# Opening phase reworked: memory activations and the first six key-projection weight blocks packed into one streamed tensor, sum of squares taken from the stream, three early accumulators moved to the second PSUM pool

A Trainium2 kernel in Tile, reviewed for correctness before it was run.

## The reference

~~~python
import math
import jax, jax.numpy as jnp
from jax import lax
import numpy as np
D_MODEL = 2048
BATCH = 1
SEQ = 256
DEPTH = 1
N_MEM = 256
CONV_WIDTH = D_MODEL // 2
CONV_K = 3
HG_HEADS = 8
HG_KEY_DIM = 128
HG_VAL_DIM = D_MODEL // 2 // HG_HEADS
HG_FWIDTH = HG_HEADS * HG_KEY_DIM
HG_VWIDTH = HG_HEADS * HG_VAL_DIM
HG_CHUNK = 64
LOG_TINY = 1e-30
MEM_HEADS = 4
MEM_HEAD_DIM = D_MODEL // 2 // MEM_HEADS
MEM_WIDTH = MEM_HEADS * MEM_HEAD_DIM
BRANCH_WIDTH = D_MODEL // 2
N_BRANCH = 3
FFN_DIM = 256 * (-(-8 * D_MODEL // (3 * 256)))
RMS_EPS = 1e-6
IN_SPLITS = [CONV_WIDTH, CONV_WIDTH, CONV_WIDTH,
             HG_FWIDTH, HG_FWIDTH, HG_VWIDTH, HG_VWIDTH,
             MEM_WIDTH,
             D_MODEL, D_MODEL, D_MODEL]
N_IN = sum(IN_SPLITS)
kernel_name = 'hybrid_conv_hgrn2_memxattn_block'
def rms_norm(x, w):
    xf = x.astype(jnp.float32)
    y = xf * lax.rsqrt(jnp.mean(xf * xf, axis=-1, keepdims=True) + RMS_EPS)
    return (y * w.astype(jnp.float32)).astype(x.dtype)
def causal_dwconv3(u, w):
    s = u.shape[1]
    up = jnp.pad(u, ((0, 0), (CONV_K - 1, 0), (0, 0)))
    return up[:, :s] * w[0] + up[:, 1:s + 1] * w[1] + up[:, 2:] * w[2]
def hgrn2_chunked(q, k, v, log_f):
    bsz, s, h, dk = q.shape
    dv = v.shape[-1]
    n = s // HG_CHUNK
    def chunks(a):
        a = a.astype(jnp.float32).reshape(bsz, n, HG_CHUNK, h, a.shape[-1])
        return jnp.moveaxis(a, 1, 0)
    qc, kc, vc = chunks(q), chunks(k), chunks(v)
    bc = jnp.cumsum(chunks(log_f), axis=2)
    mask = jnp.tril(jnp.ones((HG_CHUNK, HG_CHUNK), dtype=bool))[None, :, :, None, None]
    def step(state, inp):
        qi, ki, vi, bi = inp
        o_inter = jnp.einsum('bchk,bhkv->bchv', qi * jnp.exp(bi), state)
        diff = bi[:, :, None] - bi[:, None, :]
        decay = jnp.where(mask, jnp.exp(jnp.minimum(diff, 0.0)), 0.0)
        scores = jnp.einsum('bihk,bijhk,bjhk->bhij', qi, decay, ki)
        o_intra = jnp.einsum('bhij,bjhv->bihv', scores, vi)
        b_last = bi[:, -1]
        k_to_end = ki * jnp.exp(b_last[:, None] - bi)
        state = jnp.exp(b_last)[..., None] * state + jnp.einsum('bjhk,bjhv->bhkv', k_to_end, vi)
        return state, o_inter + o_intra
    s0 = jnp.zeros((bsz, h, dk, dv), jnp.float32)
    _, o = lax.scan(step, s0, (qc, kc, vc, bc))
    return jnp.moveaxis(o, 0, 1).reshape(bsz, s, h, dv)
def setup_inputs(seed: int = 0) -> dict:
    key = jax.random.key(seed)
    ks = jax.random.split(key, 20)
    def nrm(k, shape, scale):
        return jax.random.normal(k, shape, jnp.float32) * scale
    def gain(k):
        return 1.0 + nrm(k, (DEPTH, D_MODEL), 0.02)
    return {
        'x': nrm(ks[0], (BATCH, SEQ, D_MODEL), 1.0),
        'mem': nrm(ks[1], (BATCH, N_MEM, D_MODEL), 1.0),
        'w_in': nrm(ks[2], (DEPTH, D_MODEL, N_IN), D_MODEL ** -0.5),
        'conv_mix_w': nrm(ks[3], (DEPTH, CONV_K, CONV_WIDTH), CONV_K ** -0.5),
        'hg_lower_bounds': nrm(ks[4], (DEPTH, HG_FWIDTH), 0.1),
        'hg_norm_w': 1.0 + nrm(ks[5], (DEPTH, HG_VWIDTH), 0.02),
        'w_mem_kv': nrm(ks[6], (DEPTH, D_MODEL, 2 * MEM_WIDTH), D_MODEL ** -0.5),
        'w_branch': nrm(ks[7], (DEPTH, N_BRANCH, BRANCH_WIDTH, D_MODEL), BRANCH_WIDTH ** -0.5),
        'w_out': nrm(ks[8], (DEPTH, D_MODEL, D_MODEL), D_MODEL ** -0.5),
        'norm_mix_pre': gain(ks[9]),
        'norm_mix_post': gain(ks[10]),
        'norm_mem': gain(ks[11]),
        'norm_ffn_pre': gain(ks[12]),
        'norm_ffn_post': gain(ks[13]),
        'w_ffn_up': nrm(ks[14], (DEPTH, D_MODEL, 2 * FFN_DIM), D_MODEL ** -0.5),
        'conv_ffn_w': nrm(ks[15], (DEPTH, CONV_K, FFN_DIM), CONV_K ** -0.5),
        'conv_ffn_b': nrm(ks[16], (DEPTH, FFN_DIM), 0.01),
        'w_ffn_down': nrm(ks[17], (DEPTH, FFN_DIM, D_MODEL), FFN_DIM ** -0.5),
    }
def reference(x, mem, w_in, conv_mix_w, hg_lower_bounds, hg_norm_w, w_mem_kv, w_branch, w_out,
              norm_mix_pre, norm_mix_post, norm_mem, norm_ffn_pre, norm_ffn_post,
              w_ffn_up, conv_ffn_w, conv_ffn_b, w_ffn_down):
    bsz, s, _ = x.shape
    dt = x.dtype
    lb_soft = jax.nn.softmax(hg_lower_bounds.astype(jnp.float32), axis=0)
    lb_all = jnp.cumsum(lb_soft, axis=0) - lb_soft[0]
    split_idx = list(np.cumsum(IN_SPLITS)[:-1])
    for l in range(DEPTH):
        h = rms_norm(x, norm_mix_pre[l])
        proj = jnp.einsum('bsd,dn->bsn', h, w_in[l])
        (cb, cc, cv, hq, hf, hi, hg, mq, ga, gb, gm) = jnp.split(proj, split_idx, axis=-1)
        y_a = cb * causal_dwconv3(cc * cv, conv_mix_w[l])
        q = jax.nn.silu(hq).reshape(bsz, s, HG_HEADS, HG_KEY_DIM) * (HG_KEY_DIM ** -0.5)
        lb = jnp.clip(lb_all[l], 0.0, 1.0).reshape(HG_HEADS, HG_KEY_DIM)
        zf = hf.astype(jnp.float32).reshape(bsz, s, HG_HEADS, HG_KEY_DIM)
        log_f = jnp.logaddexp(jnp.log(lb + LOG_TINY), jnp.log1p(-lb) + jax.nn.log_sigmoid(zf))
        k = -jnp.expm1(log_f)
        vin = hi.reshape(bsz, s, HG_HEADS, HG_VAL_DIM)
        o = hgrn2_chunked(q, k, vin, log_f)
        o = o * lax.rsqrt(jnp.mean(o * o, axis=-1, keepdims=True) + RMS_EPS)
        o = o * hg_norm_w[l].astype(jnp.float32).reshape(HG_HEADS, HG_VAL_DIM)
        y_b = (o.reshape(bsz, s, HG_VWIDTH) * jax.nn.silu(hg.astype(jnp.float32))).astype(dt)
        mh = rms_norm(mem, norm_mem[l])
        mk, mv = jnp.split(jnp.einsum('bmd,dn->bmn', mh, w_mem_kv[l]), 2, axis=-1)
        qh = mq.reshape(bsz, s, MEM_HEADS, MEM_HEAD_DIM)
        kh = mk.reshape(bsz, N_MEM, MEM_HEADS, MEM_HEAD_DIM)
        vh = mv.reshape(bsz, N_MEM, MEM_HEADS, MEM_HEAD_DIM)
        sc = jnp.einsum('bshd,bmhd->bhsm', qh, kh).astype(jnp.float32) * (MEM_HEAD_DIM ** -0.5)
        p = jax.nn.softmax(sc, axis=-1).astype(dt)
        y_m = jnp.einsum('bhsm,bmhd->bshd', p, vh).reshape(bsz, s, MEM_WIDTH)
        merged = (jax.nn.sigmoid(ga) * jnp.einsum('bsc,cd->bsd', y_a, w_branch[l, 0])
                  + jax.nn.sigmoid(gb) * jnp.einsum('bsc,cd->bsd', y_b, w_branch[l, 1])
                  + jax.nn.sigmoid(gm) * jnp.einsum('bsc,cd->bsd', y_m, w_branch[l, 2]))
        mix_out = jnp.einsum('bsd,de->bse', merged, w_out[l])
        x = x + rms_norm(mix_out, norm_mix_post[l])
        h2 = rms_norm(x, norm_ffn_pre[l])
        up_g, up_v = jnp.split(jnp.einsum('bsd,df->bsf', h2, w_ffn_up[l]), 2, axis=-1)
        act = jax.nn.gelu(causal_dwconv3(up_g, conv_ffn_w[l]) + conv_ffn_b[l], approximate=True) * up_v
        ffn_out = jnp.einsum('bsf,fd->bsd', act, w_ffn_down[l])
        x = x + rms_norm(ffn_out, norm_ffn_post[l])
    return x
_drawn_inputs = setup_inputs
def setup_inputs(seed=0):
    import zlib
    import numpy as np
    out = dict(_drawn_inputs(seed))
    spreads = {}
    factors = {'hg_norm_w': 27.154,
     'norm_mix_post': 3.478,
     'norm_mem': 8.0,
     'norm_ffn_pre': 3.504,
     'norm_ffn_post': 16.631,
     'conv_ffn_b': 24.296}
    for name, (base, spread) in spreads.items():
        noise = np.random.default_rng([zlib.crc32(name.encode()), seed]).standard_normal(out[name].shape)
        drawn = base * np.exp(spread * noise) if base else spread * noise
        out[name] = __import__('jax').numpy.asarray(drawn.astype(out[name].dtype))
    for name, factor in factors.items():
        out[name] = (out[name] * factor).astype(out[name].dtype)
    return out
~~~

## The kernel before

This version passed the check below.

~~~python
from collections import deque
from contextlib import ExitStack
import concourse.bass as bass
import concourse.tile as tile
from concourse import mybir
from concourse.masks import make_identity
from concourse._compat import with_exitstack
F32 = mybir.dt.float32
F32R = mybir.dt.float32r
U8 = mybir.dt.uint8
AF = mybir.ActivationFunctionType
ALU = mybir.AluOpType
AX = mybir.AxisListType
P = 128
D = 2048
T = 256
KT = D // P
DEPTH = 1
NH = 8
HG = 2
MH = 4
FFN = 5632
FT = FFN // P
EPS = 1e-6
WARM = 16
TINY = 1e-30
COLS = {}
_n = 0
for _name, _w in (("g_pre", 16), ("g_mem", 16), ("g_ffn", 16), ("g_post", 16), ("g_fpost", 16),
                  ("hg_norm", 8), ("conv", 24), ("lbl", 8 * DEPTH), ("fconv", 3 * FT), ("fbias", FT)):
    COLS[_name] = _n
    _n += _w
NCOL = _n
class TJob:
    def __init__(self, act, nkt, done, pre=None):
        self.act, self.nkt, self.done, self.pre = act, nkt, done, pre
        self.ps = None
class NJob:
    def __init__(self, act, nkt, done, pre=None, defer=0):
        self.act, self.nkt, self.done, self.pre, self.defer = act, nkt, done, pre, defer
        self.ps = None
@with_exitstack
def block_kernel(ctx: ExitStack, tc: tile.TileContext, xT, memT, cols, wkvT, wkvN, winT, winN, wbr, wout, wup, wdown, grow, xN, w0, masks, out):
    nc = tc.nc
    outer = ctx.enter_context(tc.tile_pool(name="outer", bufs=1))
    wpool = ctx.enter_context(tc.tile_pool(name="wpool", bufs=1))
    tmp = ctx.enter_context(tc.tile_pool(name="tmp", bufs=1))
    pacc = ctx.enter_context(tc.tile_pool(name="pacc", bufs=4, space=bass.MemoryType.PSUM))
    psm = ctx.enter_context(tc.tile_pool(name="psm", bufs=4, space=bass.MemoryType.PSUM))
    phase1 = ExitStack()
    ph = phase1.enter_context(tc.tile_pool(name="ph", bufs=1))
    def small():
        return psm.tile([P, 512], F32, name="sm", tag="sm")
    def t256(name="t256", bufs=6):
        return tmp.tile([P, T], F32, name=name, tag="t256", bufs=bufs)
    col_sb = outer.tile([P, NCOL], F32, name="col_sb")
    def col(name, i):
        c = COLS[name] + i
        return col_sb[:, c:c + 1]
    def split(dst, src):
        nc.scalar.copy(dst[:, 0:T], src)
        nc.vector.tensor_tensor(dst[:, T:2 * T], src, dst[:, 0:T], op=ALU.subtract)
    def split_scaled(dst, src, g):
        nc.scalar.activation(dst[:, 0:T], src, AF.Copy, scale=g)
        nc.vector.scalar_tensor_tensor(dst[:, T:2 * T], src, g, dst[:, 0:T], op0=ALU.mult, op1=ALU.subtract)
    def rstd_from(dst, ps_sum, n):
        nc.scalar.activation(dst, ps_sum, AF.Ln, bias=eps_c[0:dst.shape[0]], scale=1.0 / n)
        nc.scalar.activation(dst, dst, AF.Exp, scale=-0.5)
    def rstd_refined(dst, ps_sum, n, t):
        v = t
        nc.vector.tensor_scalar(v, ps_sum, 1.0 / n, EPS, op0=ALU.mult, op1=ALU.add)
        rstd_from(dst, ps_sum, n)
        nc.vector.tensor_tensor(v, v, dst, op=ALU.mult)
        nc.vector.tensor_tensor(v, v, dst, op=ALU.mult)
        nc.vector.tensor_scalar(v, v, -0.5, 1.5, op0=ALU.mult, op1=ALU.add)
        nc.vector.tensor_tensor(dst, dst, v, op=ALU.mult)
    def gather(ps, rstd=None, name="ev"):
        o = t256(name)
        nc.scalar.copy(o, ps[:, T:2 * T])
        nc.vector.tensor_tensor(o, ps[:, 0:T], o, op=ALU.add)
        if rstd is not None:
            nc.vector.tensor_tensor(o, o, rstd, op=ALU.mult)
        return o
    queue = deque()
    def bg(n):
        while n > 0 and queue:
            try:
                next(queue[0][1])
                n -= 1
            except StopIteration:
                queue.popleft()
    def drain(tag):
        while any(t == tag for t, _ in queue):
            bg(1)
    st = {}
    mem_sb = ph.tile([P, KT, T], F32, name="mem_sb", tag="s16")
    nc.sync.dma_start(col_sb, cols)
    tc.keep_in_program_order(nc.scalar.preload_act_table_set("natural_log_exp_and_others"))
    eps_c = outer.tile([P, 1], F32, name="eps_c")
    nc.vector.memset(eps_c, EPS)
    ones = outer.tile([P, P], F32, name="ones")
    nc.vector.memset(ones, 1.0)
    inv128 = outer.tile([P, 2], F32, name="inv128")
    nc.vector.memset(inv128, 1.0 / P)
    ident = outer.tile([P, P], F32, name="ident")
    make_identity(nc, ident)
    warm = small()
    for _ in range(WARM):
        nc.tensor.matmul(warm[:, 0:P], lhsT=ones, rhs=ones, start=True, stop=True)
    def sum_squares(src, dst):
        q = ph.tile([P, 2, 4, T], F32, name="sq", tag="hgw")
        for c in range(4):
            nc.scalar.square(q[:, min(c, 1)], src[:, 4 * c:4 * c + 4])
            if c:
                nc.vector.tensor_tensor(q[:, 0], q[:, 0], q[:, 1], op=ALU.add)
            yield
        nc.vector.tensor_tensor(q[:, 0, 0:2], q[:, 0, 0:2], q[:, 0, 2:4], op=ALU.add)
        nc.vector.tensor_tensor(dst, q[:, 0, 0], q[:, 0, 1], op=ALU.add)
    def rstd_of(acc, dst, n=D):
        ps = small()
        nc.tensor.matmul(ps[:, 0:T], lhsT=ones, rhs=acc, start=True, stop=True)
        rstd_refined(dst, ps[:, 0:T], n, acc)
    def rstd_cols(rstd, dst):
        ps = small()
        for tt in range(2):
            nc.tensor.matmul(ps[:, 2 * tt:2 * tt + 2], lhsT=rstd[:, tt * P:(tt + 1) * P], rhs=inv128, start=True, stop=True)
        nc.vector.tensor_copy(dst, ps[:, 0:4])
    def start_norm(key, tag, pool):
        a = pool.tile([P, KT, 2 * T], F32R, name=f"a_{key}", tag=tag)
        rs = outer.tile([P, T], F32, name=f"rs_{key}", tag="rs_" + key)
        rc = outer.tile([P, 4], F32, name=f"rc_{key}")
        st["a_" + key], st["rs_" + key], st["rc_" + key] = a, rs, rc
    def norm_operand(src, gname, key):
        for kt in range(KT):
            split_scaled(st["a_" + key][:, kt], src[:, kt], col(gname, kt))
            yield
    def norm_scale(src, key):
        rs, rc = st["rs_" + key], st["rc_" + key]
        acc = tmp.tile([P, T], F32, name="sqacc", tag="sqacc", bufs=2)
        yield from sum_squares(src, acc)
        rstd_of(acc, rs)
        rstd_cols(rs, rc)
        yield
    start_norm("mem", "b32", ph)
    mem_split = norm_operand(mem_sb, "g_mem", "mem")
    def load_x():
        x_sb = ph.tile([P, KT, T], F32, name="x_sb", tag="y16")
        for c in range(4):
            nc.sync.dma_start(x_sb[:, 4 * c:4 * c + 4], xT[:, 4 * c:4 * c + 4])
            yield
        start_norm("x", "a32", outer)
        yield from norm_operand(x_sb, "g_pre", "x")
        yield from norm_scale(x_sb, "x")
    def constants():
        mask = ph.tile([P, 1280], U8, name="mask")
        for lo, hi in ((0, 640), (640, 1280)):
            m = ph.tile([P, 640], F32, name="maskf", tag="Q")
            nc.sync.dma_start(m, masks[:, lo:hi])
            nc.vector.tensor_copy(mask[:, lo:hi], m)
            yield
        st["mask0"], st["mask"] = mask[:, 0:128], mask[:, 128:].rearrange("p (l c) -> p l c", l=3)
        lb3 = [col_sb[:, COLS["lbl"] + 8 * d:COLS["lbl"] + 8 * (d + 1)] for d in range(DEPTH)]
        c8 = lambda n: outer.tile([P, NH], F32, name=n)
        mx, e, tot, lb = c8("lb_mx"), [c8(f"lb_e{d}") for d in range(DEPTH)], c8("lb_tot"), c8("lb")
        nc.vector.tensor_copy(mx, lb3[0])
        for d in range(1, DEPTH):
            nc.vector.tensor_tensor(mx, mx, lb3[d], op=ALU.max)
        for d in range(DEPTH):
            nc.vector.tensor_tensor(e[d], lb3[d], mx, op=ALU.subtract)
            nc.scalar.activation(e[d], e[d], AF.Exp)
            if d == 0:
                nc.vector.tensor_copy(tot, e[d])
            else:
                nc.vector.tensor_tensor(tot, tot, e[d], op=ALU.add)
        nc.vector.reciprocal(tot, tot)
        nc.vector.tensor_tensor(e[0], e[0], tot, op=ALU.mult)
        nc.vector.tensor_tensor(lb, e[0], e[0], op=ALU.subtract)
        nc.vector.tensor_scalar(lb, lb, 0.0, 1.0, op0=ALU.max, op1=ALU.min)
        om, l1p, la, dl = c8("one_m_lb"), c8("l1p"), c8("la"), c8("dl")
        nc.vector.tensor_scalar(om, lb, -1.0, 1.0, op0=ALU.mult, op1=ALU.add)
        nc.scalar.activation(l1p, om, AF.Ln)
        nc.vector.tensor_scalar(la, lb, TINY, 1e15, op0=ALU.add, op1=ALU.mult)
        nc.scalar.activation(la, la, AF.Ln)
        nc.vector.tensor_scalar(la, la, -34.538776394910684, None, op0=ALU.add)
        nc.vector.tensor_tensor(dl, l1p, la, op=ALU.subtract)
        nc.vector.tensor_scalar(om, om, float(P) ** -0.5, None, op0=ALU.mult)
        st["om"], st["l1p"], st["la"], st["dl"] = om, l1p, la, dl
        yield
    def k_done(i):
        def f(ps):
            if i == 0:
                st["kT"] = outer.tile([P, 8, 2 * T], F32R, name="kT", tag="c16")
            split(st["kT"][:, i], gather(ps, st["rs_mem"]))
        return f
    def mv_done(cg):
        def f(ps, tt):
            if cg == 0 and tt == 0:
                st["mv"] = ph.tile([P, 2, 2, 1024], F32R, name="mv", tag="s16")
                queue.append(("x", load_x()))
                queue.append(("const", constants()))
            cs, rc = slice(cg * 512, (cg + 1) * 512), st["rc_mem"][:, 2 * tt:2 * tt + 1]
            hi, lo = st["mv"][:, 0, tt, cs], st["mv"][:, 1, tt, cs]
            nc.scalar.activation(hi, ps, AF.Copy, scale=rc)
            nc.vector.scalar_tensor_tensor(lo, ps, rc, hi, op0=ALU.mult, op1=ALU.subtract)
        return f
    def hv_done(cg):
        def f(ps, tt):
            nc.scalar.activation(hg_v()[:, tt, cg * 512:(cg + 1) * 512], ps, AF.Copy, scale=st["rc_x"][:, 2 * tt:2 * tt + 1])
        return f
    def q_done(i):
        def f(ps):
            if i % 2 == 0:
                st["mq"] = ph.tile([P, 2, 2 * T], F32R, name="mq", tag="mq")
            split(st["mq"][:, i % 2], gather(ps, st["rs_x"]))
            if i % 2 == 1:
                queue.append(("attn", attend(i // 2, st["mq"])))
        return f
    def attend(h, q):
        if h == 0:
            st["ym"] = ph.tile([P, 8, 2 * T], F32R, name="ym", tag="y16")
        kT, v, ym = st["kT"], st["mv"], st["ym"]
        scale = 1.0 / 16.0
        ptp = small()
        for s in range(2):
            sc = small()
            for kt in range(2):
                for n, (ql, kl) in enumerate(((0, 0), (0, T), (T, 0))):
                    nc.tensor.matmul(sc[:, 0:T], lhsT=q[:, kt, ql + s * P:ql + (s + 1) * P], rhs=kT[:, 2 * h + kt, kl:kl + T],
                                     start=kt == 0 and n == 0, stop=kt == 1 and n == 2)
            mx = tmp.tile([P, 3], F32, name="mx", tag="mx", bufs=4)
            nc.vector.tensor_reduce(mx[:, 0:1], sc[:, 0:T], axis=AX.X, op=ALU.max)
            nc.vector.tensor_scalar(mx[:, 0:1], mx[:, 0:1], -scale, None, op0=ALU.mult)
            p = t256("p")
            nc.scalar.activation(p, sc[:, 0:T], AF.Exp, bias=mx[:, 0:1], scale=scale, accum_out=mx[:, 1:2])
            nc.vector.reciprocal(mx[:, 2:3], mx[:, 1:2])
            nc.vector.tensor_scalar(p, p, mx[:, 2:3], None, op0=ALU.mult)
            yield
            for m in range(2):
                nc.tensor.transpose(ptp[:, m * T + s * P:m * T + (s + 1) * P], p[:, m * P:(m + 1) * P], ident)
            yield
        pT = ph.tile([P, 2, 2, T], F32R, name="pT", tag="hgw")
        parts = pT.rearrange("p l a b -> p l (a b)")
        nc.scalar.copy(parts[:, 0], ptp)
        nc.vector.tensor_tensor(parts[:, 1], ptp, parts[:, 0], op=ALU.subtract)
        yield
        for vt in range(2):
            yp = small()
            for m in range(2):
                c = h * 256 + vt * P
                for n, (vl, pl) in enumerate(((0, 0), (0, 1), (1, 0))):
                    nc.tensor.matmul(yp[:, 0:T], lhsT=v[:, vl, m, c:c + P], rhs=pT[:, pl, m],
                                     start=m == 0 and n == 0, stop=m == 1 and n == 2)
            split(ym[:, 2 * h + vt], yp[:, 0:T])
            yield
    def hg_buf(i):
        if "hgb" not in st:
            st["hgb"] = ph.tile([P, 4, NH, T], F32, name="hgb", tag="b32")
        return st["hgb"][:, i]
    def hg_done(slot, i):
        def f(ps):
            dst = hg_buf(slot)[:, i]
            if slot == 0:
                nc.vector.tensor_tensor(dst, gather(ps), st["rs_x"], op=ALU.mult)
            else:
                nc.scalar.activation(dst, gather(ps, st["rs_x"]), AF.Silu)
        return f
    def hg_v():
        return hg_buf(2).rearrange("p (t a) c -> p t (a c)", t=2)
    def recurrence(g):
        if g == 0:
            st["yb"] = outer.tile([P, 8, 2 * T], F32R, name="yb", tag="c16")
        yb = st["yb"]
        hs = slice(g * HG, (g + 1) * HG)
        z, q, gs, v = hg_buf(0)[:, hs], hg_buf(1)[:, hs], hg_buf(3)[:, hs], hg_v()
        flat = lambda a: a.rearrange("p h t -> p (h t)")
        w = ph.tile([P, 4, HG, T], F32, name="hgw", tag="hgw")
        k, x, f = w[:, 0], w[:, 1], w[:, 2]
        nc.scalar.activation(x, z, AF.Abs)
        nc.scalar.activation(x, x, AF.Exp, scale=-1.0)
        yield
        nc.scalar.activation(x, x, AF.Ln, bias=1.0)
        nc.vector.scalar_tensor_tensor(k, z, 0.0, x, op0=ALU.max, op1=ALU.add)
        yield
        nc.vector.scalar_tensor_tensor(z, z, 0.0, x, op0=ALU.min, op1=ALU.subtract)
        nc.scalar.activation(k, k, AF.Exp, scale=-1.0)
        yield
        for i in range(HG):
            h = g * HG + i
            nc.vector.tensor_scalar(k[:, i], k[:, i], st["om"][:, h:h + 1], -TINY * float(P) ** -0.5, op0=ALU.mult, op1=ALU.add)
            nc.scalar.activation(x[:, i], z[:, i], AF.Abs, bias=st["dl"][:, h:h + 1])
            nc.vector.tensor_scalar(z[:, i], z[:, i], st["l1p"][:, h:h + 1], st["la"][:, h:h + 1], op0=ALU.add, op1=ALU.max)
        yield
        nc.scalar.activation(x, x, AF.Exp, scale=-1.0)
        nc.scalar.activation(x, x, AF.Ln, bias=1.0)
        yield
        nc.vector.tensor_tensor(z, z, x, op=ALU.add)
        nc.vector.tensor_scalar(z, z, 0.0, None, op0=ALU.min)
        yield
        S = ph.tile([P, HG * 2, P], F32, name="S", tag="S")
        SX = ph.tile([P, HG, P], F32, name="SX", tag="SX")
        Q = ph.tile([P, HG * 2, 192], F32, name="Q", tag="Q")
        Qf = flat(Q)
        zf, xf, ff, kf, qf = flat(z), flat(x), flat(f), flat(k), flat(q)
        pair = lambda a: a.rearrange("p (a two) -> p a two", two=2)
        zv, xv, qv = pair(zf), pair(xf), pair(qf)
        nc.vector.tensor_copy(Q[:, :, 0:P], qf.rearrange("p (a b) -> p a b", b=P))
        qo = Q[:, :, P:192]
        nc.scalar.activation(qo, zv[:, :, 1].rearrange("p (a b) -> p a b", b=64), AF.Exp)
        nc.vector.tensor_tensor(qo, qo, qv[:, :, 1].rearrange("p (a b) -> p a b", b=64), op=ALU.mult)
        nc.vector.tensor_copy(xv[:, :, 0], zv[:, :, 1])
        nc.vector.memset(xv[:, :, 1], 0.0)
        nc.vector.tensor_tensor(zv[:, :, 1], zv[:, :, 1], zv[:, :, 0], op=ALU.add)
        yield
        def scores(lhs, i):
            ps = small()
            for t in range(2):
                nc.tensor.matmul(ps[:, t * 192:(t + 1) * 192], lhsT=lhs[:, i, t * P:(t + 1) * P], rhs=Q[:, 2 * i + t], start=True, stop=True)
            return ps
        for i in range(HG):
            ps = scores(k, i)[:, 0:384].rearrange("p (t c) -> p t c", c=192)
            Si = S[:, 2 * i:2 * i + 2]
            nc.vector.tensor_tensor(Si, ps[:, :, 0:P], ident[:, None, :].to_broadcast([P, 2, P]), op=ALU.mult)
            nc.vector.copy_predicated(Si.rearrange("p t (a two) -> p t a two", two=2)[:, :, :, 1],
                                      st["mask0"].rearrange("p (t a) -> p t a", t=2), ps[:, :, P:192])
            yield
        for l, b in enumerate((2, 8, 32)):
            quad = lambda a: a.rearrange("p (a f r) -> p a f r", f=4, r=b)
            zv, xv, qv = quad(zf), quad(xf), quad(qf)
            Qv = Qf.rearrange("p (a g r) -> p a g r", g=6, r=b)
            na = HG * 64 // b
            T_ = zv[:, :, :, b - 1:b]
            bc = lambda a, n: a.to_broadcast([P, na, n, b])
            nc.vector.tensor_tensor(Qv[:, :, 3:5], zv[:, :, 2:4], bc(T_[:, :, 1:3], 2), op=ALU.add)
            nc.scalar.activation(Qv[:, :, 0:3], zv[:, :, 1:4], AF.Exp)
            nc.vector.tensor_tensor(Qv[:, :, 5:6], Qv[:, :, 4:5], bc(T_[:, :, 1:2], 1), op=ALU.add)
            nc.scalar.activation(ff, xf, AF.Exp)
            yield
            u = tmp.tile([P, 64, 2], F32, name="u", tag="u", bufs=1)[:, 0:na, :, None]
            nc.vector.tensor_tensor(u[:, :, 1:2], T_[:, :, 2:3], T_[:, :, 3:4], op=ALU.add)
            nc.vector.tensor_tensor(u[:, :, 0:1], T_[:, :, 1:2], u[:, :, 1:2], op=ALU.add)
            nc.vector.tensor_tensor(xv[:, :, 2:3], xv[:, :, 2:3], bc(T_[:, :, 3:4], 1), op=ALU.add)
            nc.vector.tensor_tensor(xv[:, :, 0:2], xv[:, :, 0:2], bc(u, 2), op=ALU.add)
            yield
            nc.vector.tensor_tensor(zv[:, :, 2:4], Qv[:, :, 3:6:2], bc(T_[:, :, 0:1], 2), op=ALU.add)
            nc.vector.tensor_tensor(zv[:, :, 1:2], zv[:, :, 1:2], bc(T_[:, :, 0:1], 1), op=ALU.add)
            nc.scalar.activation(Qv[:, :, 3:6], Qv[:, :, 3:6], AF.Exp)
            nc.vector.tensor_tensor(ff, ff, kf, op=ALU.mult)
            yield
            nc.vector.tensor_tensor(Qv[:, :, 0:3], Qv[:, :, 0:3], qv[:, :, 1:4], op=ALU.mult)
            nc.vector.tensor_tensor(Qv[:, :, 3:5], Qv[:, :, 3:5], qv[:, :, 2:4], op=ALU.mult)
            nc.vector.tensor_tensor(Qv[:, :, 5:6], Qv[:, :, 5:6], qv[:, :, 3:4], op=ALU.mult)
            yield
            for i in range(HG):
                ps = scores(f, i)[:, 0:384].rearrange("p (a g r) -> p a g r", g=6, r=b)
                sv = flat(S[:, 2 * i:2 * i + 2]).rearrange("p (a f r) -> p a f r", f=4, r=b)
                mv = st["mask"][:, l].rearrange("p (a g r) -> p a g r", g=6, r=b)
                for lo, n in ((0, 3), (3, 2), (5, 1)):
                    nc.vector.copy_predicated(sv[:, :, 4 - n:4], mv[:, :, lo:lo + n], ps[:, :, lo:lo + n])
                yield
        half = lambda a: a.rearrange("p (a f r) -> p a f r", f=2, r=P)
        zv, xv, fv, kv, qv = half(zf), half(xf), half(ff), half(kf), half(qf)
        nc.scalar.activation(fv[:, :, 0], xv[:, :, 0], AF.Exp)
        nc.scalar.activation(fv[:, :, 1], zv[:, :, 1], AF.Exp)
        nc.vector.tensor_tensor(fv[:, :, 0], fv[:, :, 0], kv[:, :, 0], op=ALU.mult)
        nc.vector.tensor_tensor(fv[:, :, 1], fv[:, :, 1], qv[:, :, 1], op=ALU.mult)
        yield
        ps = small()
        for i in range(HG):
            nc.tensor.matmul(ps[:, i * P:(i + 1) * P], lhsT=f[:, i, 0:P], rhs=f[:, i, P:2 * P], start=True, stop=True)
        nc.vector.tensor_copy(SX, ps[:, 0:HG * P].rearrange("p (a b) -> p a b", b=P))
        yield
        for i in range(HG):
            h = g * HG + i
            vc = slice(h * P, (h + 1) * P)
            o = small()
            nc.tensor.matmul(o[:, 0:P], lhsT=v[:, 0, vc], rhs=S[:, 2 * i], start=True, stop=True)
            nc.tensor.matmul(o[:, P:T], lhsT=v[:, 1, vc], rhs=S[:, 2 * i + 1], start=True, stop=False)
            nc.tensor.matmul(o[:, P:T], lhsT=v[:, 0, vc], rhs=SX[:, i], start=False, stop=True)
            sq = t256("osq")
            nc.scalar.square(sq, o[:, 0:T])
            nc.tensor.matmul(o[:, T:2 * T], lhsT=ones, rhs=sq, start=True, stop=True)
            yield
            rs = t256("ors")
            rstd_from(rs, o[:, T:2 * T], P)
            y = t256("oy")
            nc.vector.scalar_tensor_tensor(y, o[:, 0:T], col("hg_norm", h), gs[:, i], op0=ALU.mult, op1=ALU.mult)
            nc.vector.tensor_tensor(y, y, rs, op=ALU.mult)
            yield
            split(yb[:, h], y)
            yield
    pads = {}
    def padded(key, i, n):
        if (key, i % n) not in pads:
            t = outer.tile([P, T + 2], F32, name=f"pad_{key}{i % n}")
            nc.vector.memset(t[:, 0:2], 0.0)
            pads[key, i % n] = t
        return pads[key, i % n]
    def c_done(which, i):
        def f(ps):
            if which == 0:
                st["cc"] = gather(ps, st["rs_x"])
            elif which == 1:
                o = gather(ps, st["rs_x"])
                u = padded("u", i, 2)
                nc.vector.tensor_tensor(u[:, 2:], o, st["cc"], op=ALU.mult)
                c = t256("conv")
                nc.vector.tensor_scalar(c, u[:, 2:T + 2], col("conv", 16 + i), None, op0=ALU.mult)
                nc.vector.scalar_tensor_tensor(c, u[:, 1:T + 1], col("conv", 8 + i), c, op0=ALU.mult, op1=ALU.add)
                nc.vector.scalar_tensor_tensor(c, u[:, 0:T], col("conv", i), c, op0=ALU.mult, op1=ALU.add)
                st["cconv"] = c
            else:
                if i == 0:
                    st["ya"] = ph.tile([P, 8, 2 * T], F32R, name="ya", tag="y16")
                o = gather(ps, st["rs_x"])
                nc.vector.tensor_tensor(o, o, st["cconv"], op=ALU.mult)
                split(st["ya"][:, i], o)
        return f
    def gate_done(i):
        def f(ps):
            sg = ph.tile([P, T], F32, name="sg", tag="sg", bufs=3)
            o = gather(ps, st["rs_x"])
            nc.scalar.activation(o, o, AF.Exp, scale=-1.0)
            nc.scalar.activation(o, o, AF.Ln, bias=1.0)
            nc.scalar.activation(sg, o, AF.Exp, scale=-1.0)
            st["gate", i] = sg
        return f
    def branch_done(b, i):
        def f(ps):
            o = gather(ps)
            if b == 0:
                if i == 0:
                    st["merged"] = ph.tile([P, KT, T], F32, name="merged", tag="s16")
                nc.vector.tensor_tensor(st["merged"][:, i], o, st["gate", i], op=ALU.mult)
                return
            m = st["merged"][:, i]
            nc.vector.tensor_tensor(o, o, st["gate", i], op=ALU.mult)
            nc.vector.tensor_tensor(m, m, o, op=ALU.add)
            if b == 2:
                if i == 0:
                    st["a_m"] = ph.tile([P, KT, 2 * T], F32R, name="a_m", tag="b32")
                split(st["a_m"][:, i], m)
        return f
    def load_mix():
        st["mix"] = ph.tile([P, 2, D], F32, name="mix", tag="s16")
        st["xn"] = ph.tile([P, 2, D], F32, name="xn", tag="y16")
        st["gp"] = ph.tile([P, D], F32, name="gp", tag="hgw")
        nc.gpsimd.dma_start(st["gp"], grow[0].partition_broadcast(P))
        for tt in range(2):
            nc.gpsimd.dma_start(st["xn"][:, tt], xN[tt])
    def mix_done(cg):
        def f(ps, tt):
            if cg == 0 and tt == 0:
                load_mix()
            rs = post_norm(ps, tt, cg, "s1", st["mix"], st["gp"])
            if cg == 3:
                st["r1", tt] = rs
                if tt == 1:
                    residual_operand()
        return f
    def post_norm(ps, tt, cg, key, dst, row):
        cs = slice(cg * 512, (cg + 1) * 512)
        if cg == 0 and tt == 0:
            st[key] = outer.tile([P, 2, 4], F32, name=key, tag="ssum", bufs=2)
            st[key + "w"] = outer.tile([P, 2, 6], F32, name=key + "w", tag="sswk", bufs=2)
        sums, w = st[key][:, tt], st[key + "w"][:, tt]
        tot, base, h, r, r1 = (w[:, i:i + 1] for i in range(5))
        with tc.high_priority():
            nc.scalar.activation(small(), ps, AF.Square, accum_out=sums[:, cg:cg + 1])
            if cg == 3:
                nc.scalar.activation(r, sums[:, 3:4], AF.Ln, bias=base, scale=1.0 / D)
                nc.scalar.activation(r, r, AF.Exp, scale=-0.5)
                nc.vector.tensor_scalar(h, sums[:, 3:4], 1.0 / D, base, op0=ALU.mult, op1=ALU.add)
                nc.vector.tensor_scalar(h, h, -0.5, None, op0=ALU.mult)
                nc.vector.tensor_scalar(h, h, r, r, op0=ALU.mult, op1=ALU.mult)
                nc.vector.tensor_scalar(r1, h, 1.5, r, op0=ALU.add, op1=ALU.mult)
            nc.vector.tensor_tensor(dst[:, tt, cs], ps, row[:, cs], op=ALU.mult)
            if cg == 2:
                nc.vector.tensor_reduce(tot, sums[:, 0:3], axis=AX.X, op=ALU.add)
                nc.vector.tensor_scalar(base, tot, 1.0 / D, EPS, op0=ALU.mult, op1=ALU.add)
        return r1
    def residual_operand():
        x1 = outer.tile([P, 2, D], F32, name="x1", tag="c16")
        a = outer.tile([P, KT, 2 * T], F32R, name="a_x1", tag="a32")
        s2 = outer.tile([P, 2, 4], F32, name="s2")
        st["x1"], st["a_x1"] = x1, a
        with tc.high_priority():
            for c in range(4):
                cs = slice(c * 512, (c + 1) * 512)
                for tt in range(2):
                    nc.vector.scalar_tensor_tensor(x1[:, tt, cs], st["mix"][:, tt, cs], st["r1", tt], st["xn"][:, tt, cs], op0=ALU.mult, op1=ALU.add)
                for k2 in range(2):
                    ps = small()
                    for t in range(2):
                        for j in range(2):
                            kt = 4 * c + 2 * k2 + j
                            nc.tensor.transpose(ps[:, j * T + t * P:j * T + (t + 1) * P], x1[:, t, kt * P:(kt + 1) * P], ident)
                    for j in range(2):
                        kt = 4 * c + 2 * k2 + j
                        split_scaled(a[:, kt], ps[:, j * T:(j + 1) * T], col("g_ffn", kt))
                if c == 0:
                    load_to(st["unit"] + 3, True)
        st["rs_f"] = outer.tile([P, T], F32, name="rs_f", tag="rs_x")
        for t in range(2):
            for c in range(4):
                nc.scalar.activation(small(), x1[:, t, c * 512:(c + 1) * 512], AF.Square, accum_out=s2[:, t, c:c + 1])
            w = outer.tile([P, 3], F32, name="rt", tag="rt", bufs=2)
            nc.vector.tensor_reduce(w[:, 0:1], s2[:, t], axis=AX.X, op=ALU.add)
            rstd_refined(w[:, 1:2], w[:, 0:1], D, w[:, 2:3])
            dg = t256("dg")[:, 0:P]
            nc.vector.tensor_scalar(dg, ident, w[:, 1:2], None, op0=ALU.mult)
            ps = small()
            nc.tensor.matmul(ps[:, 0:P], lhsT=ones, rhs=dg, start=True, stop=True)
            nc.vector.tensor_copy(st["rs_f"][:, t * P:(t + 1) * P], ps[:, 0:P])
    def up_done(which, i):
        def f(ps):
            if which == 0:
                if i == 0:
                    phase1.close()
                    st["fp"] = ctx.enter_context(tc.tile_pool(name="fp", bufs=1))
                u = padded("u", i, 2)
                o = gather(ps)
                nc.vector.tensor_tensor(u[:, 2:], o, st["rs_f"], op=ALU.mult)
                c = t256("conv")
                nc.vector.tensor_scalar(c, u[:, 2:T + 2], col("fconv", 2 * FT + i), col("fbias", i), op0=ALU.mult, op1=ALU.add)
                nc.vector.scalar_tensor_tensor(c, u[:, 1:T + 1], col("fconv", FT + i), c, op0=ALU.mult, op1=ALU.add)
                nc.vector.scalar_tensor_tensor(c, u[:, 0:T], col("fconv", i), c, op0=ALU.mult, op1=ALU.add)
                nc.scalar.activation(c, c, AF.Gelu_apprx_tanh)
                st["gelu"] = c
            else:
                o = gather(ps, st["rs_f"])
                nc.vector.tensor_tensor(o, o, st["gelu"], op=ALU.mult)
                a = st["fp"].tile([P, 2 * T], F32R, name=f"act{i}", tag=f"act{i}")
                st["act", i] = a
                split(a, o)
        return f
    def down_done(cg):
        def f(ps, tt):
            if cg == 0 and tt == 0:
                tail = outer.tile([P, 3, D], F32, name="tail", tag="a32")
                st["ffn"], st["gf"] = tail[:, 0:2], tail[:, 2]
                nc.gpsimd.dma_start(st["gf"], grow[1].partition_broadcast(P))
                tc.keep_in_program_order(nc.scalar.preload_act_table_set("natural_log_exp_and_others"))
            rs = post_norm(ps, tt, cg, "s3", st["ffn"], st["gf"])
            if cg == 3:
                with tc.high_priority():
                    for c in range(4):
                        cs = slice(c * 512, (c + 1) * 512)
                        f = st["ffn"][:, tt, cs]
                        nc.vector.scalar_tensor_tensor(f, f, rs, st["x1"][:, tt, cs], op0=ALU.mult, op1=ALU.add)
                        nc.sync.dma_start(out[tt, :, cs], f)
        return f
    pieces = []
    def t_stream(src, jobs):
        blocks = [(j, kt) for j in jobs for kt in range(j.nkt)]
        for n in range(len(blocks) // 16):
            pieces.append((src[n], blocks[16 * n:16 * n + 16]))
    def n_stream(src, jobs):
        blocks = [(j, kt) for j in jobs for kt in range(j.nkt)]
        for n in range(len(blocks) // 4):
            pieces.append((src[n], blocks[4 * n:4 * n + 4]))
    key = lambda k: (lambda kt: st[k][:, kt])
    a_mem, a_x, a_m, a_x1 = key("a_mem"), key("a_x"), key("a_m"), key("a_x1")
    first = [TJob(a_mem, KT, k_done(i)) for i in range(3)]
    t_stream(wkvT, [TJob(a_mem, KT, k_done(i)) for i in range(3, 8)])
    n_stream(wkvN, [NJob(a_mem, KT, mv_done(cg)) for cg in range(2)])
    sec = lambda s, n=8: winT[s:s + n]
    t_stream(sec(48), [TJob(a_x, KT, q_done(i), (lambda: drain("x")) if i == 0 else None) for i in range(8)])
    def start_recurrence():
        drain("attn")
        drain("const")
        tc.keep_in_program_order(nc.scalar.preload_act_table_set("natural_log_exp_and_others"))
        for g in range(NH // HG):
            queue.append(("hg", recurrence(g)))
    t_stream(sec(32), [TJob(a_x, KT, hg_done(0, i)) for i in range(8)])
    t_stream(sec(24), [TJob(a_x, KT, hg_done(1, i)) for i in range(8)])
    t_stream(sec(40), [TJob(a_x, KT, hg_done(3, i)) for i in range(8)])
    n_stream(winN, [NJob(a_x, KT, hv_done(cg)) for cg in range(2)])
    def branch(b, sec0, y, pre):
        for i in range(0, KT, 2):
            t_stream(winT[sec0 + i:sec0 + i + 2], [TJob(a_x, KT, gate_done(i + j), pre if i + j == 0 else None) for j in range(2)])
            t_stream(wbr[b, i // 2:i // 2 + 1], [TJob(key(y), 8, branch_done({2: 0, 0: 1, 1: 2}[b], i + j)) for j in range(2)])
    branch(2, 56 + 32, "ym", start_recurrence)
    for i in range(8):
        for w, sc in ((0, 8), (1, 16), (2, 0)):
            t_stream(winT[sc + i:sc + i + 1], [TJob(a_x, KT, c_done(w, i))])
    branch(0, 56, "ya", None)
    branch(1, 56 + 16, "yb", lambda: drain("hg"))
    n_stream(wout, [NJob(a_m, KT, mix_done(cg), defer=4 if cg == 3 else 0) for cg in range(4)])
    for i in range(FT):
        t_stream(wup[i:i + 1], [TJob(a_x1, KT, up_done(0, i))])
        t_stream(wup[FT + i:FT + i + 1], [TJob(a_x1, KT, up_done(1, i))])
    n_stream(wdown, [NJob(lambda kt: st["act", kt], FT, down_done(i), defer=8 if i == 3 else 0) for i in range(4)])
    units = []
    steps = [1, 1] + [2] * 7
    for q, nk in enumerate(steps):
        k0 = sum(steps[:q])
        units.append((w0[:, k0 * 384:(k0 + nk) * 384], nk * 384, [(j, k0 + k) for k in range(nk) for j in first]))
    for src, blocks in pieces:
        nb = len(blocks) // 2
        units.append((src, 2048, blocks[:nb]))
        units.append((None, 0, blocks[nb:]))
    halves = []
    def load(n, pinned=False):
        src, width, blocks = units[n]
        if src is not None:
            if n < len(steps):
                k0 = sum(steps[:n])
                nc.sync.dma_start(mem_sb[:, k0:k0 + steps[n]], memT[:, k0:k0 + steps[n]])
            if n >= len(steps) or n % 2 == 0:
                st["w"], st["hf"] = wpool.tile([P, 2048], F32, name="w", tag="w", bufs=3), 0
            nc.sync.dma_start(st["w"][:, st["hf"]:st["hf"] + width], src)
        width = width % 1024 or 1024
        if n < len(steps):
            for _ in range(steps[n]):
                next(mem_split)
        wsl = st["w"][:, st["hf"]:st["hf"] + width]
        st["hf"] += 1024
        wh = wpool.tile([P, 1024], F32R, name="wh", tag="wh", bufs=4)
        wl = wpool.tile([P, 1024], F32R, name="wl", tag="wl", bufs=4)
        ops = (nc.scalar.copy(wh[:, 0:width], wsl),
               nc.vector.tensor_tensor(wl[:, 0:width], wsl, wh[:, 0:width], op=ALU.subtract))
        if pinned:
            for op in ops:
                tc.keep_in_program_order(op)
        halves.append((wh, wl, blocks))
        if n == len(steps):
            for _ in norm_scale(mem_sb, "mem"):
                pass
    def multiply(n):
        wh, wl, blocks = halves[n]
        halves[n] = None
        for b, (job, kt) in enumerate(blocks):
            first, last = kt == 0, kt == job.nkt - 1
            if first and job.pre:
                job.pre()
            if isinstance(job, TJob):
                if first:
                    job.ps = pacc.tile([P, 512], F32, name="acc", tag="acc")
                a = job.act(kt)
                sl = slice(b * P, (b + 1) * P)
                nc.tensor.matmul(job.ps, lhsT=wh[:, sl], rhs=a, start=first, stop=False)
                nc.tensor.matmul(job.ps[:, 0:T], lhsT=wl[:, sl], rhs=a[:, 0:T], start=False, stop=last)
            else:
                if first:
                    job.ps = [pacc.tile([P, 512], F32, name="acc", tag="acc") for _ in range(2)]
                    job.late = []
                a = job.act(kt)
                w0_, w1_ = wh[:, b * 512:(b + 1) * 512], wl[:, b * 512:(b + 1) * 512]
                def product(tt, kt=kt, a=a, w0_=w0_, w1_=w1_, job=job):
                    hi, lo = a[:, tt * P:(tt + 1) * P], a[:, T + tt * P:T + (tt + 1) * P]
                    nc.tensor.matmul(job.ps[tt], lhsT=hi, rhs=w0_, start=kt == 0, stop=False)
                    nc.tensor.matmul(job.ps[tt], lhsT=hi, rhs=w1_, start=False, stop=False)
                    nc.tensor.matmul(job.ps[tt], lhsT=lo, rhs=w0_, start=False, stop=kt == job.nkt - 1)
                product(0)
                if job.nkt - kt <= job.defer:
                    job.late.append(product)
                else:
                    product(1)
                if last:
                    job.done(job.ps[0], 0)
                    for p in job.late:
                        p(1)
                    job.done(job.ps[1], 1)
                    job.ps = job.late = None
                continue
            if last:
                job.done(job.ps)
                job.ps = None
    def load_to(n, pinned=False):
        while len(halves) <= min(n, len(units) - 1):
            load(len(halves), pinned)
    for n in range(len(units)):
        st["unit"] = n
        load_to(n + 2)
        multiply(n)
        load_to(n + 3)
        bg(1)
def kernel(**inputs):
    import numpy as np
    import concourse.bacc as bacc
    from concourse.bass_utils import run_bass_kernel_spmd
    a = {k: np.asarray(v) for k, v in inputs.items()}
    C = np.ascontiguousarray
    def fm(v):
        return C(v.reshape(T, KT, P).transpose(2, 1, 0))
    def blocks(w):
        k, n = w.shape
        b = w.reshape(k // P, P, n // P, P).transpose(2, 0, 1, 3).reshape(-1, 16, P, P)
        return C(b.transpose(0, 2, 1, 3)).reshape(-1, P, 2048)
    def natural(w):
        k, n = w.shape
        b = w.reshape(k // 512, 4, P, n // 512, 512).transpose(3, 0, 2, 1, 4)
        return C(b).reshape(-1, P, 2048)
    def cv(v):
        return v.reshape(-1, P).T
    j = np.arange(P)[:, None]
    masks = [np.tile((j // 2 == np.arange(64)) & (j % 2 == 0), 2)]
    for b in (2, 8, 32):
        sb = np.arange(32 // b)[:, None, None]
        cols = np.concatenate([np.broadcast_to(4 * sb + np.arange(n)[:, None], (32 // b, n, b)) for n in (3, 2, 1)], axis=1)
        masks.append(np.tile(j // b == cols.reshape(1, 192), 2))
    w_in = a["w_in"][0]
    wkv = blocks(a["w_mem_kv"][0][:, 0:1024])
    arrays = {
        "xT": fm(a["x"][0]),
        "memT": fm(a["mem"][0]),
        "cols": C(np.concatenate([cv(a[n]) for n in (
            "norm_mix_pre", "norm_mem", "norm_ffn_pre", "norm_mix_post", "norm_ffn_post", "hg_norm_w",
            "conv_mix_w", "hg_lower_bounds", "conv_ffn_w", "conv_ffn_b")], axis=1)),
        "wkvT": wkv[3:],
        "wkvN": natural(a["w_mem_kv"][0][:, 1024:2048]),
        "winT": blocks(np.concatenate([w_in[:, 0:5120], w_in[:, 6144:]], axis=1)),
        "winN": natural(w_in[:, 5120:6144]),
        "wbr": C(np.stack([blocks(a["w_branch"][0, b]) for b in range(3)])),
        "wout": natural(a["w_out"][0]),
        "wup": blocks(a["w_ffn_up"][0]),
        "wdown": natural(a["w_ffn_down"][0]),
        "grow": C(np.concatenate([a["norm_mix_post"], a["norm_ffn_post"]], axis=0)),
        "xN": C(a["x"][0].reshape(2, P, D)),
        "w0": C(wkv[0:3].reshape(3, P, KT, P).transpose(1, 2, 0, 3)).reshape(P, KT * 384),
        "masks": C(np.concatenate(masks, axis=1).astype(np.float32)),
    }
    nc = bacc.Bacc("TRN2", target_bir_lowering=False, num_devices=1)
    args = [nc.dram_tensor(n, v.shape, mybir.dt.from_np(v.dtype), kind="ExternalInput").ap() for n, v in arrays.items()]
    args.append(nc.dram_tensor("out", (2, P, D), F32, kind="ExternalOutput").ap())
    with tile.TileContext(nc) as tc:
        block_kernel(tc, *args)
    r = run_bass_kernel_spmd(nc, [arrays], core_ids=[0])
    return np.asarray(r.results[0]["out"]).reshape(1, T, D)
~~~

## The change

The change shortens the start of the kernel. One DRAM tensor `lead` carries, for each of the 16 contraction tiles, 256 columns of transposed memory and 128 columns for each of six key-projection outputs, so each load brings everything one step needs. Six output jobs rather than three then accumulate while the stream arrives, three in `pacc` and three in `psm`. The squared sum for the memory norm is built pair by pair from the staged tiles, the resident `mem_sb` goes away, and the column constants load through the scalar queue while 11 warm-up matmuls run.

~~~diff
--- before.py
+++ after.py
@@ -21,9 +21,10 @@
 MH = 4
 FFN = 5632
 FT = FFN // P
 EPS = 1e-6
-WARM = 16
+WARM = 11
+LEAD = 6
 TINY = 1e-30
 COLS = {}
 _n = 0
 for _name, _w in (("g_pre", 16), ("g_mem", 16), ("g_ffn", 16), ("g_post", 16), ("g_fpost", 16),
@@ -33,15 +34,15 @@
 NCOL = _n
 class TJob:
     def __init__(self, act, nkt, done, pre=None):
         self.act, self.nkt, self.done, self.pre = act, nkt, done, pre
-        self.ps = None
+        self.ps, self.small = None, False
 class NJob:
     def __init__(self, act, nkt, done, pre=None, defer=0):
         self.act, self.nkt, self.done, self.pre, self.defer = act, nkt, done, pre, defer
         self.ps = None
 @with_exitstack
-def block_kernel(ctx: ExitStack, tc: tile.TileContext, xT, memT, cols, wkvT, wkvN, winT, winN, wbr, wout, wup, wdown, grow, xN, w0, masks, out):
+def block_kernel(ctx: ExitStack, tc: tile.TileContext, xT, lead, cols, wkvT, wkvN, winT, winN, wbr, wout, wup, wdown, grow, xN, masks, out):
     nc = tc.nc
     outer = ctx.enter_context(tc.tile_pool(name="outer", bufs=1))
     wpool = ctx.enter_context(tc.tile_pool(name="wpool", bufs=1))
     tmp = ctx.enter_context(tc.tile_pool(name="tmp", bufs=1))
@@ -92,10 +93,9 @@
     def drain(tag):
         while any(t == tag for t, _ in queue):
             bg(1)
     st = {}
-    mem_sb = ph.tile([P, KT, T], F32, name="mem_sb", tag="s16")
-    nc.sync.dma_start(col_sb, cols)
+    nc.scalar.dma_start(col_sb, cols)
     tc.keep_in_program_order(nc.scalar.preload_act_table_set("natural_log_exp_and_others"))
     eps_c = outer.tile([P, 1], F32, name="eps_c")
     nc.vector.memset(eps_c, EPS)
     ones = outer.tile([P, P], F32, name="ones")
@@ -141,9 +141,26 @@
         rstd_of(acc, rs)
         rstd_cols(rs, rc)
         yield
     start_norm("mem", "b32", ph)
-    mem_split = norm_operand(mem_sb, "g_mem", "mem")
+    def mem_operand(kt, src):
+        split_scaled(st["a_mem"][:, kt], src, col("g_mem", kt))
+    def mem_squares(pair, src):
+        if pair == 0:
+            st["msq"] = ph.tile([P, 2, 4, T], F32, name="msq", tag="hgw")
+        q = st["msq"]
+        acc = q[:, 0, 0:2]
+        if pair == 0:
+            nc.scalar.square(acc, src)
+            return
+        part = q[:, 1, 0:2] if pair % 2 else q[:, 1, 2:4]
+        nc.scalar.square(part, src)
+        nc.vector.tensor_tensor(acc, acc, part, op=ALU.add)
+        if pair == KT // 2 - 1:
+            tot = tmp.tile([P, T], F32, name="sqacc", tag="sqacc", bufs=2)
+            nc.vector.tensor_tensor(tot, q[:, 0, 0], q[:, 0, 1], op=ALU.add)
+            rstd_of(tot, st["rs_mem"])
+            rstd_cols(st["rs_mem"], st["rc_mem"])
     def load_x():
         x_sb = ph.tile([P, KT, T], F32, name="x_sb", tag="y16")
         for c in range(4):
             nc.sync.dma_start(x_sb[:, 4 * c:4 * c + 4], xT[:, 4 * c:4 * c + 4])
@@ -559,10 +576,12 @@
         for n in range(len(blocks) // 4):
             pieces.append((src[n], blocks[4 * n:4 * n + 4]))
     key = lambda k: (lambda kt: st[k][:, kt])
     a_mem, a_x, a_m, a_x1 = key("a_mem"), key("a_x"), key("a_m"), key("a_x1")
-    first = [TJob(a_mem, KT, k_done(i)) for i in range(3)]
-    t_stream(wkvT, [TJob(a_mem, KT, k_done(i)) for i in range(3, 8)])
+    first = [TJob(a_mem, KT, k_done(i)) for i in range(LEAD)]
+    for job in first[LEAD // 2:]:
+        job.small = True
+    t_stream(wkvT, [TJob(a_mem, KT, k_done(i)) for i in range(LEAD, 8)])
     n_stream(wkvN, [NJob(a_mem, KT, mv_done(cg)) for cg in range(2)])
     sec = lambda s, n=8: winT[s:s + n]
     t_stream(sec(48), [TJob(a_x, KT, q_done(i), (lambda: drain("x")) if i == 0 else None) for i in range(8)])
     def start_recurrence():
@@ -589,44 +608,52 @@
     for i in range(FT):
         t_stream(wup[i:i + 1], [TJob(a_x1, KT, up_done(0, i))])
         t_stream(wup[FT + i:FT + i + 1], [TJob(a_x1, KT, up_done(1, i))])
     n_stream(wdown, [NJob(lambda kt: st["act", kt], FT, down_done(i), defer=8 if i == 3 else 0) for i in range(4)])
-    units = []
-    steps = [1, 1] + [2] * 7
-    for q, nk in enumerate(steps):
-        k0 = sum(steps[:q])
-        units.append((w0[:, k0 * 384:(k0 + nk) * 384], nk * 384, [(j, k0 + k) for k in range(nk) for j in first]))
+    LW = T + LEAD * P
+    units = [(None, LEAD * P, [(job, kt) for job in first]) for kt in range(KT)]
     for src, blocks in pieces:
         nb = len(blocks) // 2
-        units.append((src, 2048, blocks[:nb]))
-        units.append((None, 0, blocks[nb:]))
+        units.append((src, 1024, blocks[:nb]))
+        units.append((None, 1024, blocks[nb:]))
     halves = []
+    def halve(wsl, width, blocks, pinned=False, cuts=1):
+        wh = wpool.tile([P, 1024], F32R, name="wh", tag="wh", bufs=4)
+        wl = wpool.tile([P, 1024], F32R, name="wl", tag="wl", bufs=4)
+        for c in range(cuts):
+            cs = slice(c * width // cuts, (c + 1) * width // cuts)
+            ops = (nc.scalar.copy(wh[:, cs], wsl[:, cs]),
+                   nc.vector.tensor_tensor(wl[:, cs], wsl[:, cs], wh[:, cs], op=ALU.subtract))
+            if pinned:
+                for op in ops:
+                    tc.keep_in_program_order(op)
+        halves.append((wh, wl, blocks))
+    def load_lead(kt):
+        width, blocks = units[kt][1:]
+        if kt % 2 == 0:
+            st["w"] = wpool.tile([P, 2048], F32, name="w", tag="w", bufs=3)
+        w = st["w"].rearrange("p (k c) -> p k c", k=2)
+        cuts = [0, T + LEAD // 2 * P, LW] if kt == 0 else [0, LW] if kt == 1 else None
+        if cuts:
+            for lo, hi in zip(cuts, cuts[1:]):
+                nc.sync.dma_start(w[:, kt % 2, lo:hi], lead[:, kt, lo:hi])
+        elif kt % 2 == 0:
+            nc.sync.dma_start(w, lead[:, kt:kt + 2])
+        mem_operand(kt, w[:, kt % 2, 0:T])
+        halve(w[:, kt % 2, T:LW], width, blocks, cuts=2 if kt == 0 else 1)
+        if kt % 2:
+            mem_squares(kt // 2, w[:, :, 0:T])
     def load(n, pinned=False):
+        if n < KT:
+            load_lead(n)
+            return
         src, width, blocks = units[n]
         if src is not None:
-            if n < len(steps):
-                k0 = sum(steps[:n])
-                nc.sync.dma_start(mem_sb[:, k0:k0 + steps[n]], memT[:, k0:k0 + steps[n]])
-            if n >= len(steps) or n % 2 == 0:
-                st["w"], st["hf"] = wpool.tile([P, 2048], F32, name="w", tag="w", bufs=3), 0
-            nc.sync.dma_start(st["w"][:, st["hf"]:st["hf"] + width], src)
-        width = width % 1024 or 1024
-        if n < len(steps):
-            for _ in range(steps[n]):
-                next(mem_split)
+            st["w"], st["hf"] = wpool.tile([P, 2048], F32, name="w", tag="w", bufs=3), 0
+            nc.sync.dma_start(st["w"], src)
         wsl = st["w"][:, st["hf"]:st["hf"] + width]
-        st["hf"] += 1024
-        wh = wpool.tile([P, 1024], F32R, name="wh", tag="wh", bufs=4)
-        wl = wpool.tile([P, 1024], F32R, name="wl", tag="wl", bufs=4)
-        ops = (nc.scalar.copy(wh[:, 0:width], wsl),
-               nc.vector.tensor_tensor(wl[:, 0:width], wsl, wh[:, 0:width], op=ALU.subtract))
-        if pinned:
-            for op in ops:
-                tc.keep_in_program_order(op)
-        halves.append((wh, wl, blocks))
-        if n == len(steps):
-            for _ in norm_scale(mem_sb, "mem"):
-                pass
+        st["hf"] += width
+        halve(wsl, width, blocks, pinned)
     def multiply(n):
         wh, wl, blocks = halves[n]
         halves[n] = None
         for b, (job, kt) in enumerate(blocks):
@@ -634,9 +661,9 @@
             if first and job.pre:
                 job.pre()
             if isinstance(job, TJob):
                 if first:
-                    job.ps = pacc.tile([P, 512], F32, name="acc", tag="acc")
+                    job.ps = small() if job.small else pacc.tile([P, 512], F32, name="acc", tag="acc")
                 a = job.act(kt)
                 sl = slice(b * P, (b + 1) * P)
                 nc.tensor.matmul(job.ps, lhsT=wh[:, sl], rhs=a, start=first, stop=False)
                 nc.tensor.matmul(job.ps[:, 0:T], lhsT=wl[:, sl], rhs=a[:, 0:T], start=False, stop=last)
@@ -700,15 +727,16 @@
         cols = np.concatenate([np.broadcast_to(4 * sb + np.arange(n)[:, None], (32 // b, n, b)) for n in (3, 2, 1)], axis=1)
         masks.append(np.tile(j // b == cols.reshape(1, 192), 2))
     w_in = a["w_in"][0]
     wkv = blocks(a["w_mem_kv"][0][:, 0:1024])
+    lead = np.concatenate([fm(a["mem"][0])] + [wkv[i].reshape(P, KT, P) for i in range(LEAD)], axis=2)
     arrays = {
         "xT": fm(a["x"][0]),
-        "memT": fm(a["mem"][0]),
+        "lead": C(lead),
         "cols": C(np.concatenate([cv(a[n]) for n in (
             "norm_mix_pre", "norm_mem", "norm_ffn_pre", "norm_mix_post", "norm_ffn_post", "hg_norm_w",
             "conv_mix_w", "hg_lower_bounds", "conv_ffn_w", "conv_ffn_b")], axis=1)),
-        "wkvT": wkv[3:],
+        "wkvT": wkv[LEAD:],
         "wkvN": natural(a["w_mem_kv"][0][:, 1024:2048]),
         "winT": blocks(np.concatenate([w_in[:, 0:5120], w_in[:, 6144:]], axis=1)),
         "winN": natural(w_in[:, 5120:6144]),
         "wbr": C(np.stack([blocks(a["w_branch"][0, b]) for b in range(3)])),
@@ -716,9 +744,8 @@
         "wup": blocks(a["w_ffn_up"][0]),
         "wdown": natural(a["w_ffn_down"][0]),
         "grow": C(np.concatenate([a["norm_mix_post"], a["norm_ffn_post"]], axis=0)),
         "xN": C(a["x"][0].reshape(2, P, D)),
-        "w0": C(wkv[0:3].reshape(3, P, KT, P).transpose(1, 2, 0, 3)).reshape(P, KT * 384),
         "masks": C(np.concatenate(masks, axis=1).astype(np.float32)),
     }
     nc = bacc.Bacc("TRN2", target_bir_lowering=False, num_devices=1)
     args = [nc.dram_tensor(n, v.shape, mybir.dt.from_np(v.dtype), kind="ExternalInput").ap() for n, v in arrays.items()]
~~~

## The check

The check is the build for the chip, then a run in the instruction-level simulator with its race detector on. The run must end, and the outputs must be finite and agree with the reference within bounds. The ways it can end:

A. it passes
B. a data race: two accesses to the same memory (SBUF, PSUM or DRAM) that nothing orders, a PSUM bank conflict among them
C. a semaphore race: a wait that different increments can meet, or an increment or clear that is not ordered with a wait and can change what the wait sees
D. deadlock or hang: instructions wait on each other for ever, whether the build finds the cycle, the simulator stops, or the run times out
E. NaN or inf turns up in an output or on the way
F. wrong values: finite, but they differ from the reference by more than the check allows
G. a read of memory that was never written or still holds another tile's data, or an access out of bounds
H. the build refuses the kernel: no space, an operand or instruction that the hardware rules do not allow, or a check of the builder such as low-precision accumulation
I. the chip stops the program with an error

## The review, before the run

**PSUM slots (least trust).** `psm` has four one-bank slots and `pacc` four, which fills all eight banks. `warm` takes one `sm` slot and is never read, so that slot is free once its 11 matmuls end. Jobs 3, 4 and 5 take the other three at `multiply(0)` and hold them through `multiply(15)`.

`load(15)` is called at the end of trip 12 (`load_to(n + 3)`) and needs two more `small()` tiles. `rstd_of` takes the slot `warm` left. `rstd_cols` multiplies by `rs`, which exists only after `rstd_refined` has finished reading the first tile, so that same slot is free again.

Even if `rstd_cols` had to wait for job 3, nothing would cycle. Job 3 releases its bank after the first two operations of `gather`, which do not use `rc_mem`. No other `sm` tile is first written in between, and `bg` has an empty queue until `mv_done`. Jobs 0 to 2 take three `acc` slots and job 6 the fourth. No deadlock.

**Accumulation bits.** Each of the six interleaved groups owns a whole bank. Its first matmul covers all 512 columns with `start=first`, and the low-part matmul follows on `0:T`. No other group's start clears these bits.

**Staging tile `w`, 3 slots.** One tile serves kt and kt+1. The DMAs for kt 0 cover 0:640 and 640:1024, kt 1 covers 0:1024, and later even kt loads `lead[:, kt:kt + 2]` for both halves. Odd kt above 1 issues nothing and reads the half already loaded. Readers are `mem_operand`, `halve` and, at odd kt, `mem_squares`. All of them precede the fourth allocation at kt 6, and Tile orders the reuse.

The two cuts at kt 0 read 256:640 and 640:1024, each inside one of the two DMA ranges. All 768 columns of `wh` and `wl` that the six blocks read are written; 768:1024 is neither written nor read.

**`wh`/`wl`, 4 slots.** At most units n to n+3 are live, as before. `pinned` still reaches `halve` from `load`.

**`msq`.** It takes the single `hgw` slot at 8 KiB, the size of the largest other users, and its last read comes before x's `sq` is written. Pair 0 writes `acc`; pairs 1 to 7 alternate between `q[:, 1, 0:2]` and `q[:, 1, 2:4]`, each squared before it is added. `q[:, 0, 2:4]` is never read. All 16 tiles are counted once, and `tot` adds the two halves. The reference kept in `st["msq"]` does not hold the slot: `st["mv"]` and `st["merged"]` were already kept that way under `s16`.

**Order of the norm.** `rs_mem` is written in `load(15)`, before `multiply(15)` calls `k_done`. `rc_mem` is first read later, in `mv_done`.

**Layout.** `wkv[i].reshape(P, KT, P)` is row, contraction tile, column. Concatenated after `fm(mem)` it gives [128, 16, 256 + 768] = [128, 16, 1024]. Block b reads `wh[:, b*P:(b+1)*P]`, which is job b. `wkv[LEAD:]` leaves two blocks for jobs 6 and 7, so two pieces of 16. The array order matches the new parameter list, with `memT` and `w0` gone from both sides.

**Unit list.** Sixteen lead units come first. Unit 16 has a source and sets `st["hf"] = 0`, and unit 17 reads from 1024. No use of `steps`, `mem_split` or `mem_sb` remains.

**Space.** `s16` is now first used by `mv`, at the same 16 KiB. Other tags keep their sizes.

**Queues.** `col_sb` now loads by a DMA from the scalar queue. It is a plain copy, which the Trainium skill's page "DMA: Bandwidth & Descriptors" allows from ACT, and Tile makes the `col(...)` readers wait. The preload pinned after it does not depend on it.

**Numerics.** Splits and products are unchanged. Only the order of the fp32 square sums differs, followed by the same refinement. Fewer warm-up matmuls change no value.

Chances: A 93%, B 1%, C 0.5%, D 2%, E 0.5%, F 1%, G 0.5%, H 1.3%, I 0.2%.

Forecast: A

## The result

The version passed the check. It also gave the right result on a Trainium2 chip.

## Why

The run shows that the version passed, and that it gave the right result on a chip. No part was left out and run, so the reasons below come from the code.

**Banks in the second PSUM pool.** `psm` has `bufs=4`. In code order, `warm` is written first, then jobs 3, 4 and 5 take banks through `job.ps = small() if job.small else pacc.tile(...)` in `multiply(0)`. They hold those banks until their last contraction tile, in `multiply(15)`. The norm's tiles come in `load(15)`, which `load_to(n + 3)` reaches at the end of trip 12, before that release.

What makes room is that nothing reads `warm`, so its bank is free after its 11 matmuls. `rstd_of` takes it. `rstd_cols` uses `rs` as its left operand, and `rs` exists only after the statements that read the first norm tile. The same bank therefore serves both.

A seventh early job held in `psm` would have used up the spare bank, and the norm would then have had to wait for a job to close. Whether that would stall or merely delay was not run.

**Row buffers at the closing trip.** Six `gather` calls follow one another in `multiply(15)`, and `t256` has six slots. Each result is multiplied by `rs_mem` before it is split. The chain that makes `rs_mem` takes no `t256` slot: `rstd_refined(dst, ps[:, 0:T], n, acc)` works in `acc`. The six closing jobs can all hold a slot without blocking the norm.

**Accumulation.** Six sums are open at once, but each owns a 512-column bank. The Trainium skill's page "PSUM — Partial Sum Buffer" says that a group's first matmul clears the written-bits of the whole bank over the quadrants it writes. Each job's 512 fp32 columns fill a bank, so two could not fit in one; narrower interleaved groups sharing a bank, each with its own `start=True`, would lose partial sums on a chip with no error. That was not run.

**The packed row.** `LW = T + LEAD * P` is 256 + 768 = 1024, exactly half of the staging tile. With `LEAD` at 7 it would be 1152 and overrun the half. With 5 it would be 896, and the whole-tile copy `nc.sync.dma_start(w, lead[:, kt:kt + 2])` would not match in shape. Neither was run.

At kt 0 the two copies cover 0:640 and 640:1024. The two pieces of `halve` read 256:640 and 640:1024. `mem_operand` reads 0:256. Each reads only what has been loaded, and Tile orders it behind the copy.

**Matching weights to jobs.** `range(LEAD, 8)` in `t_stream` and `wkv[LEAD:]` on the host move together. Leaving the host slice at 3 would have fed job 6 the weights of job 3, giving finite wrong numbers. That was not run.

**Sum of squares.** Pair 0 writes `acc` directly, and pairs 1 to 7 square into one half of `q[:, 1]` before adding. Sixteen tiles are counted once. Had pair 0 taken the same square-and-add path as the others, `acc` would have been read before any write.

`mem_squares` runs at odd kt, when both halves of `w` are loaded. Its reads come in code order before the fourth staging tile, at kt 6, reuses the first slot.

**What the evidence does not settle.** No timing is printed, so whether the opening is shorter is unknown. The size of the numerical margin is not shown either.

## On a chip

Here each of the six early groups opens with a `start=True` matmul over its whole bank, which clears the written-bits that an earlier kernel left behind, as the code and the page "PSUM — Partial Sum Buffer" of the Trainium skill together show. The version also gave the right result on a Trainium2 chip. Whether 11 warm-up matmuls suit the chip's clock is a matter of speed, on which nothing is shown.

## The review in hindsight

The forecast was right. The deciding step was the bank count: "`warm` takes one `sm` slot and is never read, so that slot is free once its 11 matmuls end", together with the remark that `rstd_cols` needs `rs` and so comes after the first norm tile has been read. It placed the norm at the end of trip 12 and the jobs' release at `multiply(15)`, which is the order that matters.

There is one real gap. The fallback argument says that job 3 "releases its bank after the first two operations of `gather`", but those operations write a `t256` tile, and the `t256` slots were not counted. The count closes it: job 3 takes the fourth of six, and `rstd_refined` takes none, since its scratch is `acc`.

The packed row was also closed with numbers, 256 + 768 = 1024 and cuts at 640, and the host slice was checked against the job list.

## What to carry to other kernels

When a change keeps more accumulators open, list in code order every tile that takes a slot of that pool until the first one closes, including throwaway tiles and the small tiles of a side computation. Check that what the closing step needs can be made without a slot which the closing step holds. When several arrays are packed into one, recompute every cut on both the host and the device side from the same constant, because a mismatch between block list and array slice can give finite wrong numbers. Give each interleaved accumulation group its own PSUM bank where the groups write the same quadrants and each opens with its own `start=True`, since that matmul clears the written-bits across the bank in the quadrants it writes.
